# A change to a kernel

A Trainium2 kernel in Tile for eight cores. Each change is traced through the code before it is run; then its result is given, and at the end why.

## The inputs

From the reference program:

~~~python
D_MODEL = 1024
BATCH = 1
SEQ = 1024
DEPTH = 1
GRID_W = 64
CTX_LEN = 256
EPS = 1e-6
N_MOD = 6
D_RNN = 1024
RG_BLOCKS = 8
RG_BLOCK = D_RNN // RG_BLOCKS
CONV_W = 4
CONV_PAD_L = 2
RG_C = 8.0
MLA_HEADS = 8
QK_NOPE = 64
QK_ROPE = 32
V_HEAD = 64
Q_LORA = 256
KV_LORA = 128
ROPE_BASE = 10000.0
ATTN_SCALE = (QK_NOPE + QK_ROPE) ** -0.5
Q_BLOCK = 128
N_BRANCH = 2
N_EXPERTS = 16
CAPACITY_FACTOR = 2
D_EXPERT = 1024
SPLIT_POINTS = (D_RNN, 2 * D_RNN, 2 * D_RNN + Q_LORA, 2 * D_RNN + Q_LORA + KV_LORA, 2 * D_RNN + Q_LORA + KV_LORA + QK_ROPE)
D_IN = 2 * D_RNN + Q_LORA + KV_LORA + QK_ROPE + N_BRANCH * D_MODEL
kernel_name = "hybrid_rglru_mla_ecmoe_diffusion_layer"
~~~

The reference program's inputs, by name, type and shape, before any split over the cores:

~~~text
x: bfloat16 [1, 1024, 1024]
c: bfloat16 [1, 1024]
ctx: bfloat16 [1, 256, 1024]
c_ctx: bfloat16 [1024]
w_ada: bfloat16 [1, 1024, 6144]
b_ada: bfloat16 [1, 6144]
g_norm1: bfloat16 [1, 1024]
g_norm2: bfloat16 [1, 1024]
w_in: bfloat16 [1, 1024, 4512]
conv_w: bfloat16 [1, 4, 1024]
conv_b: bfloat16 [1, 1024]
rg_wa: bfloat16 [1, 2, 8, 128, 128]
rg_ba: bfloat16 [1, 2, 1024]
rg_wx: bfloat16 [1, 2, 8, 128, 128]
rg_bx: bfloat16 [1, 2, 1024]
rg_lambda: bfloat16 [1, 2, 1024]
w_rnn_out: bfloat16 [1, 1024, 1024]
g_q_lora: bfloat16 [1, 256]
w_uq: bfloat16 [1, 256, 768]
g_kv_lora: bfloat16 [1, 128]
w_uk: bfloat16 [1, 128, 512]
w_uv: bfloat16 [1, 128, 512]
g_q_nope: bfloat16 [1, 64]
g_q_rope: bfloat16 [1, 32]
g_k_nope: bfloat16 [1, 64]
g_k_rope: bfloat16 [1, 32]
w_mla_out: bfloat16 [1, 512, 1024]
w_o: bfloat16 [1, 1024, 1024]
w_router: bfloat16 [1, 1024, 16]
w_e_gate: bfloat16 [1, 16, 1024, 1024]
w_e_up: bfloat16 [1, 16, 1024, 1024]
w_e_down: bfloat16 [1, 16, 1024, 1024]
~~~

## The kernel

This version passes the check below.

~~~python
import numpy as np
from concourse import mybir
import concourse.bass as bass
import concourse.kernels.custom_comms.mesh as mesh
from concourse.libnrt import PhysicalAddress, get_dma_mask_from_physical, logical_to_physical_core_id
AF = mybir.ActivationFunctionType
ALU = mybir.AluOpType
AX = mybir.AxisListType
BF = mybir.dt.bfloat16
F16 = mybir.dt.float16
F32 = mybir.dt.float32
U32 = mybir.dt.uint32
RG = [list(range(8))]
A8 = ("core_a", "core_b", "hbm")
SCALE = 96.0 ** -0.5
EPS = 1e-6
def input_shard_spec():
    return {
        "x": (None, A8, None),
        "ctx": (None, A8, None),
        "w_uq": (None, None, A8),
        "w_uk": (None, None, A8),
        "w_uv": (None, None, A8),
        "conv_w": (None, None, A8),
        "conv_b": (None, A8),
        "rg_wa": (None, None, A8, None, None),
        "rg_ba": (None, None, A8),
        "rg_wx": (None, None, A8, None, None),
        "rg_bx": (None, None, A8),
        "rg_lambda": (None, None, A8),
        "w_rnn_out": (None, None, A8),
        "w_mla_out": (None, None, A8),
        "w_e_gate": (None, A8, None, None),
        "w_e_up": (None, A8, None, None),
        "w_e_down": (None, A8, None, None),
    }
def _rope_tables():
    t = np.arange(1024)
    row = (t // 64).astype(np.float64)
    col = (t % 64).astype(np.float64)
    inv = 10000.0 ** (-np.arange(8, dtype=np.float64) / 8)
    ang = np.concatenate([row[:, None] * inv, col[:, None] * inv], axis=1)
    return np.concatenate([np.cos(ang), np.sin(ang)], axis=1).astype(np.float32)
def kernel(tc, ins, outs):
    nc = tc.nc
    out = outs[0]
    V, S, P, T = nc.vector, nc.scalar, nc.gpsimd, nc.tensor
    def gather(o, i, pat="R p f -> S p R f", stream=None):
        mesh.tile_mesh_einops_device(tc, o, i, repeat=pat, replica_groups=RG, stream=stream)
    def a2a(o, i, pat="R p S f -> S p R f"):
        mesh.tile_mesh_einops_device(tc, o, i, rearrange=pat, replica_groups=RG)
    tri = (np.arange(128)[None, :] > np.arange(128)[:, None]).astype(np.float32) * np.float32(1e-30)
    cst_np = np.concatenate([np.eye(128, dtype=np.float32), tri, np.tile(np.arange(128, dtype=np.float32), (128, 1))], axis=1)
    cst_d = nc.inline_tensor(cst_np, name="const_tab")
    rope_d = nc.inline_tensor(_rope_tables(), name="rope_tab")
    pid = nc.sync.partition_id()
    SYNC = mybir.DependencyInfo(mybir.DependencyClass.Sync, mybir.DependencyReason.DATA)
    with (
        tc.sbuf_pool(name="big", bufs=1) as M,
        tc.sbuf_pool(name="cst", bufs=1) as C,
        tc.psum_pool(name="ps", bufs=1) as PS,
    ):
        def pa(dt=F32, name="pa"):
            return PS.tile([128, 512 if dt == F32 else 1024], dt, name=name, tag="a", bufs=5)
        def ps3(name="sps"):
            return PS.tile([128, 3, 512], F32, name=name, tag="S", bufs=1)
        def dma(o, i, eng=None, after=None):
            ins_ = (eng or nc.sync).dma_start(out=o, in_=i)
            if after is not None:
                tc.add_manual_dep(ins_.ins, after.ins.name, SYNC, reason="bandwidth")
            return ins_
        E_cm = tc.sbuf_pool(name="early", bufs=1)
        E = E_cm.__enter__()
        xo = C.tile([128, 1024], BF, name="xo")
        dma(xo[:], ins["x"][0, :, :], S)
        cc = E.tile([128, 2, 8], BF, name="cc")
        dma(cc[:, 0, :], ins["c"][0, :].rearrange("(p k) -> p k", k=8))
        dma(cc[:, 1, :], ins["c_ctx"][:].rearrange("(p k) -> p k", k=8))
        cst = C.tile([128, 384], F32, name="cst")
        idf, tri, iot = cst[:, 0:128], cst[:, 128:256], cst[:, 256:384]
        wad = M.tile([128, 8, 256], BF, name="wad", tag="B4")
        wadb = M.tile([128, 8, 512], BF, name="wadb", tag="B5")
        w_ada = ins["w_ada"][0, :, :].rearrange("(p k) n -> p k n", k=8)
        dma(wad[:], w_ada[:, :, bass.ds(pid * 256, 256)])
        dma(cst[:], cst_d[:, :], S)
        co = E.tile([32, 1024], BF, name="co", tag="gl")
        dma(co[:], ins["ctx"][0, :, :], S)
        vrow = E.tile([32, 128], BF, name="vrow", tag="rt")
        V.memset(vrow[:], 0.0)
        vrowb = E.tile([32, 128], BF, name="vrowb", tag="krs")
        V.memset(vrowb[:], 0.0)
        b_ada = ins["b_ada"][0, :].rearrange("(v n) -> v n", n=128)
        dma(vrow[0:2, :], b_ada[bass.ds(pid * 2, 2), :])
        dma(vrow[2:6, :], b_ada[bass.ds(pid * 4 + 16, 4), :])
        dma(vrow[6:14, :], ins["g_norm1"][0, :].rearrange("(v n) -> v n", n=128), S)
        dma(vrow[14:22, :], ins["g_norm2"][0, :].rearrange("(v n) -> v n", n=128), S)
        dma(vrowb[0:4, :], ins["conv_w"][0, :, :], P)
        dma(vrowb[4:5, :], ins["conv_b"][0:1, :], P)
        dma(vrowb[5:7, :], ins["rg_ba"][0, :, :], P)
        dma(vrowb[7:9, :], ins["rg_bx"][0, :, :], P)
        dma(vrowb[9:11, :], ins["rg_lambda"][0, :, :], P)
        dma(vrowb[11:13, :], ins["g_q_lora"][0, :].rearrange("(a n) -> a n", a=2), P)
        dma(vrowb[13:14, :], ins["g_kv_lora"][0:1, :], P)
        dma(vrowb[14:15, 0:64], ins["g_q_nope"][0:1, :], P)
        dma(vrowb[15:16, 0:64], ins["g_k_nope"][0:1, :], P)
        gkr = E.tile([128, 32], BF, name="gkr")
        dma(gkr[:], ins["g_k_rope"][0:1, :].to_broadcast([128, 32]), P)
        gqr = E.tile([128, 32], BF, name="gqr")
        dma(gqr[:], ins["g_q_rope"][0:1, :].to_broadcast([128, 32]), P)
        w_in = ins["w_in"][0, :, :].rearrange("(k p) n -> p k n", p=128)
        w416 = E.tile([128, 8, 416], BF, name="w416", tag="F4")
        dma(w416[:], w_in[:, :, 2048:2464])
        win = E.tile([128, 4, 8, 128], BF, name="win")
        ENG = mybir.EngineType
        man = tc.manual_schedule(engines={ENG.PE, ENG.Activation, ENG.DVE, ENG.Pool})
        man.__enter__()
        idb = C.tile([128, 128], BF, name="idb")
        idh = C.tile([128, 128], F16, name="idh")
        iot16 = C.tile([128, 128], F16, name="iot16")
        one1 = C.tile([128, 2], F16, name="one1")
        lnhalf = E.tile([128, 2], F32, name="lnhalf")
        gcol = E.tile([128, 2], F32, name="gcol")
        KTh = E.tile([97, 1280], F16, name="KTh")
        KTl = E.tile([96, 1280], F16, name="KTl")
        vaug = E.tile([128, 10, 128], F16, name="vaug")
        qt = M.tile([128, 4096], F32, name="qt", tag="B6")
        qs = qt[:, 0:768].rearrange("p (r d) -> p r d", r=8)
        kn = qt[:, 768:1408].rearrange("p (r d) -> p r d", r=10)
        sqq = qt[:, 1408:2176].rearrange("p (r d) -> p r d", r=8)
        sqk = qt[:, 2176:2816].rearrange("p (r d) -> p r d", r=10)
        qn = qt[:, 2816:3584].rearrange("p (r d) -> p r d", r=8)
        ra = qt[:, 3584:4096].rearrange("p (i r d) -> p i r d", i=4, r=8)
        r4 = qt[:, 1408:1920].rearrange("p (i r d) -> p i r d", i=4, r=8)
        P.memset(KTh[96:97, :], 1.0)
        P.memset(vaug[:, :, 64:128], 1.0)
        V.memset(one1[:], 1.0)
        V.memset(lnhalf[:, 0:1], float(np.log(0.5)))
        V.memset(lnhalf[:, 1:2], float(np.float32(1.0) + np.float32(2.0 ** -23)))
        V.memset(gcol[:, 0:1], SCALE)
        mhalf = C.tile([128, 4], F32, name="mhalf")
        P.memset(mhalf[:], -0.5)
        def rstd(o, ss, n):
            np_, w = ss.shape[0], ss.shape[1]
            P.tensor_scalar(o, ss, 1.0 / n, EPS, op0=ALU.mult, op1=ALU.add)
            P.tensor_tensor(o, o, mhalf[0:np_, 0:w], op=ALU.pow)
        def warm(n):
            wps = PS.tile([128, 512], F32, name="wps", tag="S", bufs=3)
            for _ in range(n):
                T.matmul(wps[:], idb[:], xo[:, 0:512], start=True, stop=True)
        LNEXP = "natural_log_exp_and_others"
        S.preload_act_table_set(LNEXP)
        junk = E.tile([128, 1024], F16, name="junk", tag="H1")
        ss1 = E.tile([128, 1], F32, name="ss1")
        ss2 = E.tile([32, 1], F32, name="ss2")
        rs1 = E.tile([128, 1], F32, name="rs1")
        rs2 = E.tile([32, 1], F32, name="rs2")
        xn = E.tile([128, 1024], F32, name="xn", tag="F2")
        cn = E.tile([32, 1024], F32, name="cn", tag="F3")
        se = E.tile([128, 2, 8], F32, name="se")
        sr = E.tile([128, 2, 8], F32, name="sr")
        sil = E.tile([128, 8, 4], F16, name="sil")
        S.activation(junk[:], xo[:], AF.Square, accum_out=ss1[:])
        S.activation(se[:], cc[:], AF.Exp, scale=-1.0)
        rstd(rs1[:], ss1[:], 1024)
        S.activation(junk[0:32, :], co[:], AF.Square, accum_out=ss2[:])
        rstd(rs2[:], ss2[:], 1024)
        V.tensor_copy(idb[:], idf)
        V.tensor_scalar_add(se[:], se[:], 1.0)
        V.reciprocal(sr[:], se[:])
        V.tensor_mul(se[:], sr[:], cc[:])
        for j in range(2):
            V.tensor_copy(sil[:, :, 2 * j], se[:, j, :])
            V.tensor_sub(sil[:, :, 2 * j + 1], se[:, j, :], sil[:, :, 2 * j])
        V.tensor_scalar_mul(xn[:], xo[:], rs1[:])
        warm(12)
        pv = pa(BF)
        vT = C.tile([128, 54], F32, name="vT")
        T.transpose(pv[:, 0:32], vrow[:, :], idb[0:32, 0:32])
        pm = pa()
        for j in range(2):
            for k in range(8):
                T.matmul(pm[:, 4 * j:4 * j + 4], wad[:, k, 128 * j:128 * j + 128], sil[:, k, :], start=k == 0, stop=k == 7)
        V.tensor_copy(vT[:, 0:22], pv[:, 0:22])
        msA = E.tile([128, 2, 2], F32, name="msA")
        msB = E.tile([128, 4], F32, name="msB")
        V.tensor_reduce(msA[:], pm[:, 0:8].rearrange("p (v j h) -> p v j h", v=2, h=2), axis=AX.X, op=ALU.add)
        t_m = V.tensor_add(msA[:], msA[:], vT[:, 0:2].unsqueeze(2).to_broadcast([128, 2, 2]))
        modA_ = C.tile([128, 8, 2, 2], F32, name="modA_")
        gather(modA_[:].rearrange("p r j l -> p r (j l)"), msA[:].rearrange("p j l -> p (j l)"))
        dma(win[:, 0], w_in[:, :, bass.ds(pid * 128, 128)], after=t_m)
        rope_o = E.tile([128, 32], F32, name="rope_o")
        dma(rope_o[:], rope_d[bass.ds(pid * 128, 128), :], after=t_m)
        rope_a = E.tile([128, 8, 32], F32, name="rope_a")
        dma(rope_a[:], rope_d[:, :].rearrange("(r p) j -> p r j", p=128), after=t_m)
        wuq = E.tile([128, 2, 96], BF, name="wuq")
        dma(wuq[:], ins["w_uq"][0, :, :].rearrange("(a p) n -> p a n", p=128), after=t_m)
        wukv = E.tile([128, 128], BF, name="wukv")
        dma(wukv[:, 0:64], ins["w_uk"][0, :, :], after=t_m)
        dma(wukv[:, 64:128], ins["w_uv"][0, :, :], after=t_m)
        wg = E.tile([128, 4, 128], BF, name="wg")
        dma(wg[:, 0:2, :], ins["rg_wa"][0, :, 0, :, :].rearrange("d i j -> i d j"), after=t_m)
        dma(wg[:, 2:4, :], ins["rg_wx"][0, :, 0, :, :].rearrange("d i j -> i d j"), after=t_m)
        V.tensor_scalar_mul(cn[:], co[:], rs2[:])
        px = []
        for g in range(2):
            p = pa(name="px")
            for k in range(4):
                T.transpose(p[:, 128 * k:128 * k + 128], xn[:, 128 * (4 * g + k):128 * (4 * g + k) + 128], idf)
            px.append(p)
        pc = pa()
        for k in range(8):
            T.transpose(pc[:, 32 * k:32 * k + 32], cn[:, 128 * k:128 * k + 128], idf[0:32, 0:32])
        V.tensor_copy(idh[:], idf)
        V.tensor_copy(iot16[:], iot)
        mA = modA_[:].rearrange("p r j l -> p (r j) l").rearrange("p (v k) l -> p v k l", v=2)
        modA = C.tile([128, 8, 2], F32, name="modA")
        V.scalar_tensor_tensor(modA[:], mA[:, 1], 1.0, vT[:, 6:14].unsqueeze(2).to_broadcast([128, 8, 2]), op0=ALU.add, op1=ALU.mult)
        hT = E.tile([128, 8, 160], F32, name="hT", tag="F1")
        hhi = E.tile([128, 8, 160], F16, name="hhi", tag="H2")
        hlo = E.tile([128, 8, 160], F16, name="hlo", tag="H3")
        xall = M.tile([128, 8, 8, 160], F16, name="xall", tag="B3")
        for g in range(2):
            sl = slice(4 * g, 4 * g + 4)
            pcg = pc[:, 128 * g:128 * g + 128].rearrange("p (k t) -> p k t", k=4)
            for k in (1, 3):
                kk = 4 * g + k
                S.activation(hT[:, kk, 0:128], px[g][:, 128 * k:128 * k + 128], AF.Identity, scale=modA[:, kk, 0:1], bias=mA[:, 0, kk, 0:1])
            V.tensor_mul(hT[:, sl, 128:160], pcg, modA[:, sl, 1:2].to_broadcast([128, 4, 32]))
            V.tensor_add(hT[:, sl, 128:160], hT[:, sl, 128:160], mA[:, 0, sl, 1:2].to_broadcast([128, 4, 32]))
            for k in (0, 2):
                kk = 4 * g + k
                V.tensor_scalar(hT[:, kk, 0:128], px[g][:, 128 * k:128 * k + 128], modA[:, kk, 0:1], mA[:, 0, kk, 0:1], op0=ALU.mult, op1=ALU.add)
        for g in range(2):
            sl = slice(4 * g, 4 * g + 4)
            if g == 0:
                S.copy(hhi[:, sl], hT[:, sl])
                P.tensor_sub(hlo[:, sl], hT[:, sl], hhi[:, sl])
            else:
                V.tensor_copy(hhi[:, sl], hT[:, sl])
                V.tensor_sub(hlo[:, sl], hT[:, sl], hhi[:, sl])
        gather(xall[:].rearrange("p r k t -> p r (k t)"), hhi[:].rearrange("p k t -> p (k t)"))
        warm(6)
        pz = pa()
        pzc = pa()
        for i, hh in enumerate((hhi, hlo)):
            for k in range(8):
                T.matmul(pz[:, 0:416], hh[:, k, 0:128], w416[:, k, :], start=i == 0 and k == 0, stop=i == 1 and k == 7)
        for i, hh in enumerate((hhi, hlo)):
            for k in range(8):
                T.matmul(pzc[0:32, 0:160], hh[:, k, 128:160], w416[:, k, 256:416], start=i == 0 and k == 0, stop=i == 1 and k == 7)
        pvb = pa(BF)
        T.transpose(pvb[:, 0:32], vrowb[:, :], idb[0:32, 0:32])
        zo = E.tile([128, 416], F32, name="zo")
        zc = E.tile([32, 160], F32, name="zc")
        sq = E.tile([128, 3], F32, name="sq")
        sqc = E.tile([32, 2], F32, name="sqc")
        rq = E.tile([128, 3], F32, name="rq")
        rqc = E.tile([32, 2], F32, name="rqc")
        krr = E.tile([128, 32], F32, name="krr")
        rt = E.tile([128, 4, 16], F32, name="rt", tag="rt")
        S.activation(junk[:, 0:256], pz[:, 0:256], AF.Square, scale=256 ** -0.5, accum_out=sq[:, 0:1])
        S.activation(junk[:, 256:384], pz[:, 256:384], AF.Square, scale=128 ** -0.5, accum_out=sq[:, 1:2])
        S.activation(junk[:, 384:416], pz[:, 384:416], AF.Square, scale=32 ** -0.5, accum_out=sq[:, 2:3])
        rstd(rq[:], sq[:], 1.0)
        S.activation(junk[0:32, 512:640], pzc[0:32, 0:128], AF.Square, scale=128 ** -0.5, accum_out=sqc[:, 0:1])
        S.activation(junk[0:32, 640:672], pzc[0:32, 128:160], AF.Square, scale=32 ** -0.5, accum_out=sqc[:, 1:2])
        rstd(rqc[:], sqc[:], 1.0)
        V.tensor_copy(vT[:, 22:54], pvb[:, 0:32])
        for i, (tb, gg) in enumerate(((0, 0), (1, 1), (1, 0), (0, 1))):
            P.tensor_mul(ra[:, i], rope_a[:, :, 16 * tb:16 * tb + 16], gqr[:, 16 * gg:16 * gg + 16].unsqueeze(1).to_broadcast([128, 8, 16]))
        V.tensor_scalar_mul(gcol[0:64, 0:1], vT[0:64, 36:37], SCALE)
        dg = E.tile([128, 4, 128], BF, name="dg", tag="dg")
        for k in range(4):
            V.tensor_scalar_mul(dg[:, k, :], idb[:], vT[:, 22 + k:23 + k])
        V.tensor_scalar_mul(zo[:, 0:256], pz[:, 0:256], rq[:, 0:1])
        V.tensor_scalar_mul(zo[:, 256:384], pz[:, 256:384], rq[:, 1:2])
        V.scalar_tensor_tensor(zo[:, 384:416], pz[:, 384:416], rq[:, 2:3], gkr[:], op0=ALU.mult, op1=ALU.mult)
        P.tensor_mul(rt[:, 0, :], zo[:, 384:400], rope_o[:, 0:16])
        P.tensor_mul(rt[:, 1, :], zo[:, 400:416], rope_o[:, 16:32])
        P.tensor_mul(rt[:, 2, :], zo[:, 384:400], rope_o[:, 16:32])
        P.tensor_mul(rt[:, 3, :], zo[:, 400:416], rope_o[:, 0:16])
        P.tensor_sub(krr[:, 0:16], rt[:, 0, :], rt[:, 1, :])
        P.tensor_add(krr[:, 16:32], rt[:, 2, :], rt[:, 3, :])
        V.tensor_scalar_mul(zc[:, 0:128], pzc[0:32, 0:128], rqc[:, 0:1])
        V.scalar_tensor_tensor(zc[:, 128:160], pzc[0:32, 128:160], rqc[:, 1:2], gkr[0:32, :], op0=ALU.mult, op1=ALU.mult)
        pt1 = pa()
        pt2 = pa()
        for a in range(2):
            T.transpose(pt1[:, 128 * a:128 * a + 128], zo[:, 128 * a:128 * a + 128], idf)
        T.transpose(pt1[:, 256:384], zo[:, 256:384], idf)
        T.transpose(pt1[:, 384:416], zc[:, 0:128], idf[0:32, 0:32])
        T.transpose(pt2[0:32, 128:160], zc[:, 128:160], idf[0:32, 0:32])
        T.transpose(pt2[0:32, 0:128], krr[:], idf)
        cs = E.tile([128, 832], F16, name="cs")
        krs = E.tile([32, 320], F16, name="krs", tag="krs")
        for a in range(2):
            S.activation(cs[:, 128 * a:128 * a + 128], pt1[:, 128 * a:128 * a + 128], AF.Copy, scale=vT[:, 33 + a:34 + a])
        S.activation(cs[:, 512:672], pt1[:, 256:416], AF.Copy, scale=vT[:, 35:36])
        for a in range(2):
            V.scalar_tensor_tensor(cs[:, 256 + 128 * a:384 + 128 * a], pt1[:, 128 * a:128 * a + 128], vT[:, 33 + a:34 + a], cs[:, 128 * a:128 * a + 128], op0=ALU.mult, op1=ALU.subtract)
        V.scalar_tensor_tensor(cs[:, 672:832], pt1[:, 256:416], vT[:, 35:36], cs[:, 512:672], op0=ALU.mult, op1=ALU.subtract)
        call = M.tile([128, 8, 832], F16, name="call", tag="B4")
        gather(call[:], cs[:])
        S.copy(krs[:, 0:160], pt2[0:32, 0:160])
        V.tensor_sub(krs[:, 160:320], pt2[0:32, 0:160], krs[:, 0:160])
        kra = E.tile([96, 8, 320], F16, name="kra", tag="F3")
        gather(kra[64:96, :, :], krs[:, :])
        sp = E.tile([128, 6], F32, name="sp")
        V.tensor_scalar(sp[:, 2:4], vT[:, 31:33], -1.0, 0.0, op0=ALU.mult, op1=ALU.max)
        V.scalar_tensor_tensor(sp[:, 0:2], sp[:, 2:4], 2.0, vT[:, 31:33], op0=ALU.mult, op1=ALU.add)
        S.activation(sp[:, 0:2], sp[:, 0:2], AF.Exp, scale=-1.0)
        S.activation(sp[:, 0:2], sp[:, 0:2], AF.Ln, bias=1.0)
        V.tensor_add(sp[:, 4:6], sp[:, 0:2], sp[:, 2:4])
        sc4 = E.tile([128, 2], F32, name="sc4")
        V.tensor_scalar_mul(sc4[:], sp[:, 4:6], -4.0)
        hb = E.tile([128, 4], F32, name="hb")
        V.tensor_scalar_mul(hb[:, 0:4], vT[:, 27:31], 0.5)
        zr = E.tile([128, 1286], F16, name="zr", tag="H2")
        for a, b in ((0, 2), (1026, 1029), (1285, 1286)):
            V.memset(zr[:, a:b], 0.0)
        for h in range(2):
            p = pa()
            for k in range(8):
                t_z = T.matmul(p[:], win[:, 0, k, :], xall[:, 4 * h:4 * h + 4, k, 0:128], start=k == 0, stop=k == 7)
            S.copy(zr[:, 2 + 512 * h:514 + 512 * h], p[:])
        p = pa()
        for k in range(8):
            T.matmul(p[:, 0:256], win[:, 0, k, :], xall[:, :, k, 128:160], start=k == 0, stop=k == 7)
        S.copy(zr[:, 1029:1285], p[:, 0:256])
        for i, off in ((1, 1024), (2, 2464), (3, 3488)):
            dma(win[:, i], w_in[:, :, bass.ds(pid * 128 + off, 128)], after=t_z)
        dma(wadb[:], w_ada[:, :, bass.ds(pid * 512 + 2048, 512)], after=t_z)
        wrnn = E.tile([128, 8, 128], BF, name="wrnn")
        dma(wrnn[:], ins["w_rnn_out"][0, :, :].rearrange("(r p) n -> p r n", p=128), after=t_z)
        wmla = E.tile([64, 8, 128], BF, name="wmla")
        dma(wmla[:], ins["w_mla_out"][0, :, :].rearrange("(r d) n -> d r n", d=64), after=t_z)
        wrt = C.tile([128, 8, 16], BF, name="wrt")
        dma(wrt[:], ins["w_router"][0, :, :].rearrange("(k p) e -> p k e", p=128), after=t_z)
        xc = E.tile([128, 1280], F16, name="xc", tag="H1")
        SEG = ((0, 512, 0), (512, 512, 512), (1024, 256, 1027))
        for o0, ln, b0 in SEG:
            p = pa()
            for k in range(4):
                T.matmul(p[:, 0:ln], dg[:, k, :], zr[:, b0 + k:b0 + k + ln], start=k == 0, stop=k == 3)
            V.tensor_scalar_add(xc[:, o0:o0 + ln], p[:, 0:ln], vT[:, 26:27])
        tt = E.tile([128, 2, 1280], F16, name="tt", tag="F5")
        av = [E.tile([128, 1280], F32, name=f"a{d}", tag=("F1", "F2")[d]) for d in range(2)]
        def gate(g):
            for o0, ln, b0 in SEG:
                p = pa()
                T.matmul(p[:, 0:ln], wg[:, g, :], xc[:, o0:o0 + ln], start=True, stop=True)
                dst = av[g][:, o0:o0 + ln] if g < 2 else tt[:, g - 2, o0:o0 + ln]
                S.activation(dst, p[:, 0:ln], AF.Tanh, scale=0.5, bias=hb[:, g:g + 1])
        for dst, c0 in ((KTh, 0), (KTl, 160)):
            V.tensor_copy(dst[64:96, 0:1024].rearrange("p (r t) -> p r t", r=8), kra[64:96, :, c0:c0 + 128])
            V.tensor_copy(dst[64:96, 1024:1280].rearrange("p (r t) -> p r t", r=8), kra[64:96, :, c0 + 128:c0 + 160])
        ckc = E.tile([128, 2, 8, 32], F16, name="ckc", tag="dg")
        for lo in range(2):
            V.tensor_copy(ckc[:, lo], call[:, :, 640 + 160 * lo:672 + 160 * lo])
        def kt(tile_, j, np_):
            return tile_[0:np_, 128 * j:128 * j + 128]
        def ck(j, lo):
            b0 = 672 if lo else 512
            if j < 8:
                return call[:, j, b0:b0 + 128]
            return ckc[:, lo, 4 * (j - 8):4 * (j - 8) + 4, :].rearrange("p r t -> p (r t)")
        for g in range(2):
            p = pa()
            for r in range(4):
                for j, (c0, a) in enumerate(((0, 0), (128, 1), (256, 0), (384, 1))):
                    t_q = T.matmul(p[:, 96 * r:96 * r + 96], call[:, 4 * g + r, c0:c0 + 128], wuq[:, a, :], start=j == 0, stop=j == 3)
            pr4 = p[:, 0:384].rearrange("p (r d) -> p r d", r=4)
            S.activation(sqq[:, 4 * g:4 * g + 4, :], pr4, AF.Square)
            V.tensor_copy(qs[:, 4 * g:4 * g + 4, :], pr4)
        for g, (j0, nj) in enumerate(((0, 4), (4, 4), (8, 2))):
            p = pa()
            for j in range(nj):
                T.matmul(p[:, 128 * j:128 * j + 128], ck(j0 + j, 0), wukv[:], start=True, stop=False)
                T.matmul(p[:, 128 * j:128 * j + 128], ck(j0 + j, 1), wukv[:], start=False, stop=True)
            pv_ = p[:, 0:128 * nj].rearrange("p (j d) -> p j d", j=nj)
            S.activation(sqk[:, j0:j0 + nj, :], pv_[:, :, 0:64], AF.Square)
            V.tensor_copy(kn[:, j0:j0 + nj, :], pv_[:, :, 0:64])
            S.copy(vaug[:, j0:j0 + nj, 0:64], pv_[:, :, 64:128])
        wo = M.tile([128, 8, 1024], BF, name="wo", tag="B0")
        wo_src = ins["w_o"][0, :, :].rearrange("(r p) n -> p r n", p=128)
        for q in range(4):
            dma(wo[:, 2 * q:2 * q + 2, :], wo_src[:, 2 * q:2 * q + 2, :], after=t_q)
        wex = {}
        def load_expert(nm, e, tag, after=None):
            t = M.tile([128, 8, 1024], BF, name=f"we_{nm}{e}", tag=tag)
            src = ins["w_e_" + nm][0, e, :, :].rearrange("(k p) n -> p k n", p=128)
            for q in range(4):
                dma(t[:, 2 * q:2 * q + 2, :], src[:, 2 * q:2 * q + 2, :], after=after)
            wex[nm, e] = t
        load_expert("gate", 0, "B1", t_q)
        load_expert("up", 0, "B2", t_q)
        load_expert("down", 0, "B5", t_q)
        gl = E.tile([128, 1024], F16, name="gl", tag="gl")
        tg = E.tile([128, 2, 1024], F16, name="tg")
        def gate_proj(w, h):
            dst = gl[:] if w == 1 else tg[:, w - 2]
            p = pa()
            for k in range(8):
                T.matmul(p[:], win[:, w, k, :], xall[:, 4 * h:4 * h + 4, k, 0:128], start=k == 0, stop=k == 7)
            S.activation(dst[:, 512 * h:512 * h + 512], p[:], AF.Gelu_apprx_tanh if w == 1 else AF.Tanh, scale=1.0 if w == 1 else 0.5)
        st = E.tile([128, 26], F32, name="st")
        rst = E.tile([128, 26], F32, name="rst")
        V.tensor_reduce(st[:, 16:26], sqk[:], axis=AX.X, op=ALU.add)
        V.tensor_reduce(st[:, 0:8], sqq[:, :, 0:64], axis=AX.X, op=ALU.add)
        V.tensor_reduce(st[:, 8:16], sqq[:, :, 64:96], axis=AX.X, op=ALU.add)
        V.tensor_scalar_mul(st[:, 8:16], st[:, 8:16], 2.0)
        U32 = mybir.dt.uint32
        nt = E.tile([128, 26], F32, name="nt")
        V.tensor_scalar(st[:], st[:], 1.0 / 64, EPS, op0=ALU.mult, op1=ALU.add)
        V.tensor_scalar(nt[:].bitcast(U32), st[:].bitcast(U32), 1, None, op0=ALU.logical_shift_right)
        V.tensor_scalar(rst[:].bitcast(U32), nt[:].bitcast(U32), -1, 0x5F3759DF, op0=ALU.mult, op1=ALU.add)
        for _ in range(3):
            V.tensor_mul(nt[:], rst[:], rst[:])
            V.tensor_mul(nt[:], nt[:], st[:])
            V.tensor_scalar(nt[:], nt[:], -0.5, 1.5, op0=ALU.mult, op1=ALU.add)
            V.tensor_mul(rst[:], rst[:], nt[:])
        bv = [E.tile([128, 1280], F32, name=f"b{d}", tag=("F3", "F4")[d]) for d in range(2)]
        def coef_u(d):
            V.scalar_tensor_tensor(tt[:, d, :], tt[:, d, :], 1.0, xc[:], op0=ALU.add, op1=ALU.mult)
        def coef(d):
            S.activation(av[d][:], av[d][:], AF.Exp, scale=sc4[:, d:d + 1], bias=sc4[:, d:d + 1])
            P.tensor_mul(bv[d][:], av[d][:], av[d][:])
        def coef2(d):
            S.activation(bv[d][:], bv[d][:], AF.Ln, scale=-1.0, bias=lnhalf[:, 1:2])
            S.activation(bv[d][:], bv[d][:], AF.Exp, scale=0.5, bias=lnhalf[:, 0:1])
            P.tensor_mul(bv[d][:], tt[:, d, :], bv[d][:])
        S.preload_act_table(AF.Gelu_apprx_tanh)
        gate(0)
        gate(1)
        gate_proj(1, 0)
        gate_proj(1, 1)
        S.preload_act_table_set("exp_and_others")
        V.tensor_mul(kn[:], kn[:], rst[:, 16:26].unsqueeze(2).to_broadcast([128, 10, 64]))
        V.tensor_mul(qn[:, :, 0:64], qs[:, :, 0:64], rst[:, 0:8].unsqueeze(2).to_broadcast([128, 8, 64]))
        V.tensor_mul(qs[:, :, 64:96], qs[:, :, 64:96], rst[:, 8:16].unsqueeze(2).to_broadcast([128, 8, 32]))
        x1 = qs[:, :, 64:80]
        x2 = qs[:, :, 80:96]
        V.tensor_mul(r4[:, 0], x1, ra[:, 0])
        V.tensor_mul(r4[:, 1], x2, ra[:, 1])
        V.tensor_mul(r4[:, 2], x1, ra[:, 2])
        V.tensor_mul(r4[:, 3], x2, ra[:, 3])
        V.tensor_sub(qn[:, :, 64:80], r4[:, 0], r4[:, 1])
        V.tensor_add(qn[:, :, 80:96], r4[:, 2], r4[:, 3])
        QTh = E.tile([97, 1024], F16, name="QTh")
        QTl = E.tile([96, 1024], F16, name="QTl")
        for g, (j0, nj) in enumerate(((0, 4), (4, 4), (8, 2))):
            p = pa()
            for j in range(nj):
                T.transpose(p[0:64, 128 * j:128 * j + 128], kn[:, j0 + j, :], idf)
            o1, o2 = KTh[0:64, 128 * j0:128 * (j0 + nj)], KTl[0:64, 128 * j0:128 * (j0 + nj)]
            pi = p[0:64, 0:128 * nj]
            S.activation(o1, pi, AF.Copy, scale=vT[0:64, 37:38])
            V.scalar_tensor_tensor(o2, pi, vT[0:64, 37:38], o1, op0=ALU.mult, op1=ALU.subtract)
        gate(2)
        for g in range(2):
            p = pa()
            for r in range(4):
                T.transpose(p[0:96, 128 * r:128 * r + 128], qn[:, 4 * g + r, :], idf)
            sl = slice(512 * g, 512 * g + 512)
            S.activation(QTh[0:96, sl], p[0:96, :], AF.Copy, scale=gcol[0:96, 0:1])
            V.scalar_tensor_tensor(QTl[:, sl], p[0:96, :], gcol[0:96, 0:1], QTh[0:96, sl], op0=ALU.mult, op1=ALU.subtract)
        nm = E.tile([128, 8, 97], F16, name="nm", tag="H3")
        P.memset(nm[:], 0.0)
        n3 = E.tile([128, 8, 3], F32, name="n3")
        def s_block(b):
            for i, (k0, kl) in enumerate(((0, 512), (512, 512), (1024, 256))):
                sps = PS.tile([128, 512], F32, name="sps", tag="S", bufs=3)
                T.matmul(sps[:, 0:kl], QTh[0:96, 128 * b:128 * b + 128], KTh[0:96, k0:k0 + kl], start=True, stop=True)
                V.tensor_reduce(n3[:, b, i:i + 1], sps[:, 0:kl], axis=AX.X, op=ALU.max)
        def s_row(h):
            sl = slice(4 * h, 4 * h + 4)
            V.tensor_reduce(nm[:, sl, 96], n3[:, sl, :], axis=AX.X, op=ALU.max, negate=True)
            p = pa(F16)
            for r in range(4):
                T.transpose(p[0:97, 128 * r:128 * r + 128], nm[:, 4 * h + r, :], idh[:])
            V.tensor_copy(QTh[96:97, 512 * h:512 * h + 512], p[96:97, 0:512])
        G2 = C.tile([128, 8], F32, name="G2")
        mb = C.tile([128, 2, 1024], F16, name="mb")
        mB16 = C.tile([128, 4, 8], F16, name="mB16")
        def mod_rows(i, v):
            p = pa(F16)
            for k in range(8):
                T.transpose(p[:, 128 * k:128 * k + 128], mB16[:, v, k:k + 1].to_broadcast([128, 128]), idh[:])
            V.tensor_copy(mb[:, i, :], p[:])
        s_block(0)
        coef(0)
        gate(3)
        s_block(1)
        coef(1)
        gate_proj(2, 0)
        s_block(2)
        gate_proj(2, 1)
        s_block(3)
        gate_proj(3, 0)
        s_row(0)
        coef_u(0)
        coef_u(1)
        gate_proj(3, 1)
        S.preload_act_table_set(LNEXP)
        pm = pa()
        for j in range(4):
            for k in range(8):
                T.matmul(pm[:, 2 * j:2 * j + 2], wadb[:, k, 128 * j:128 * j + 128], sil[:, k, 0:2], start=k == 0, stop=k == 7)
        V.tensor_reduce(msB[:], pm[:, 0:8].rearrange("p (v h) -> p v h", h=2), axis=AX.X, op=ALU.add)
        V.tensor_add(msB[:], msB[:], vT[:, 2:6])
        modB_ = C.tile([128, 8, 4], F32, name="modB_")
        gather(modB_[:], msB[:])
        mB = modB_[:].rearrange("p r j -> p (r j)").rearrange("p (v k) -> p v k", v=4)
        def scan(d):
            a, b = av[d], bv[d]
            if d == 0:
                V.tensor_tensor_scan(b[:, 1024:1280], a[:, 1024:1280], b[:, 1024:1280], 0.0, op0=ALU.mult, op1=ALU.add)
                V.tensor_tensor_scan(b[:, 0:1024], a[:, 0:1024], b[:, 0:1024], b[:, 1279:1280], op0=ALU.mult, op1=ALU.add)
            else:
                V.tensor_tensor_scan(b[:, 1024:1280][:, ::-1], a[:, 1024:1280][:, ::-1], b[:, 1024:1280][:, ::-1], 0.0, op0=ALU.mult, op1=ALU.add)
                V.tensor_tensor_scan(b[:, 0:1024][:, ::-1], a[:, 0:1024][:, ::-1], b[:, 0:1024][:, ::-1], b[:, 1024:1025], op0=ALU.mult, op1=ALU.add)
        atall = M.tile([64, 8, 1024], F16, name="atall", tag="B4")
        mer = E.tile([128, 1024], F16, name="mer", tag="H1")
        mall = C.tile([128, 8, 128], F16, name="mall")
        wos = wo[:].bitcast(F16)
        def attend(h, extra):
            sl = slice(512 * h, 512 * h + 512)
            o = pa(name="o_acc")
            prs = []
            for j in range(12):
                if j < 10:
                    p = pa()
                    T.matmul(p[:], kt(KTh, j, 97), QTh[:, sl], start=True, stop=False)
                    T.matmul(p[:], kt(KTh, j, 96), QTl[:, sl], start=False, stop=False)
                    T.matmul(p[:], kt(KTl, j, 96), QTh[0:96, sl], start=False, stop=True)
                    pr = E.tile([128, 512], F16, name="pr", bufs=4)
                    S.activation(pr[:], p[:], AF.Exp)
                    prs.append(pr)
                if j >= 2:
                    T.matmul(o[:], vaug[:, j - 2, :], prs[j - 2][:], start=j == 2, stop=j == 11)
                for f in extra.get(j, ()):
                    f()
            lg = E.tile([64, 512], F32, name="lg", tag="F1")
            S.activation(lg[:], o[64:128, :], AF.Ln)
            S.activation(lg[:], lg[:], AF.Exp, scale=-1.0)
            ao = E.tile([64, 512], F16, name="ao", bufs=2)
            V.tensor_mul(ao[:], o[0:64, :], lg[:])
            gather(atall[:, :, sl], ao[:])
        rnn = E.tile([128, 1024], F16, name="rnn", tag="H2")
        rnall = M.tile([128, 8, 1024], F16, name="rnall", tag="B3")
        def rnn_out():
            V.tensor_add(bv[0][:, 0:1024], bv[0][:, 0:1024], bv[1][:, 0:1024])
            V.tensor_mul(rnn[:], bv[0][:, 0:1024], gl[:])
            gather(rnall[:], rnn[:])
        def wo_scale(r):
            (P if r in (1, 4, 7) else V).tensor_mul(wos[:, r, :], wo[:, r, :], mb[:, 0, :])
        def mod_prep():
            V.tensor_copy(mB16[:], mB)
            V.tensor_scalar_mul(mB16[:, 0, :], mB[:, 0, :], 0.5)
            V.scalar_tensor_tensor(G2[:], mB[:, 2, :], 1.0, vT[:, 14:22], op0=ALU.add, op1=ALU.mult)
        attend(0, {
            0: [lambda: s_block(4), lambda: coef2(0)],
            1: [lambda: s_block(5)],
            2: [lambda: s_block(6), lambda: coef2(1)],
            3: [lambda: s_block(7)],
            5: [lambda: s_row(1), lambda: scan(0)],
            6: [mod_prep],
            7: [lambda: scan(1)],
        })
        rnn_out()
        pmA = E.tile([128, 1024], F32, name="pmA", tag="F5")
        def merge(h, g, first):
            w, src = ((wrnn, rnall), (wmla, atall))[g]
            sl = slice(512 * h, 512 * h + 512)
            p = pa()
            for r in range(8):
                T.matmul(p[:], w[:, r, :], src[:, r, sl], start=r == 0, stop=r == 7)
            if first:
                V.scalar_tensor_tensor(pmA[:, sl], tg[:, g, sl], 1.0, p[:], op0=ALU.add, op1=ALU.mult)
            else:
                t2 = E.tile([128, 512], F32, name="t2", tag="F2")
                V.scalar_tensor_tensor(t2[:], tg[:, g, sl], 1.0, p[:], op0=ALU.add, op1=ALU.mult)
                V.tensor_add(mer[:, sl], t2[:], pmA[:, sl])
        wr32 = C.tile([128, 8, 16], F32, name="wr32")
        gw = C.tile([128, 8, 16], F32, name="gw")
        lc = C.tile([128, 16], F32, name="lc")
        def router_prep():
            V.tensor_copy(wr32[:], wrt[:])
            V.tensor_mul(gw[:], wr32[:], G2[:].unsqueeze(2).to_broadcast([128, 8, 16]))
        def router_const():
            p = pa()
            for k in range(8):
                T.matmul(p[:, 0:16], mB[:, 1, k:k + 1].to_broadcast([128, 128]), wr32[:, k, :], start=k == 0, stop=k == 7)
            V.tensor_copy(lc[:], p[:, 0:16])
        load_expert("gate", 1, "B6", t_q)
        attend(1, {
            4: [lambda: mod_rows(0, 0)],
            6: [lambda: [wo_scale(r) for r in range(8)]],
            7: [lambda: mod_rows(1, 3)],
            8: [router_prep],
        })
        merge(0, 1, True)
        merge(0, 0, False)
        merge(1, 0, True)
        merge(1, 1, False)
        a2a(mall[:], mer[:].rearrange("p (s t) -> p s t", s=8))
        router_const()
        warm(5)
        E_cm.__exit__(None, None, None)
        L_cm = tc.sbuf_pool(name="late", bufs=1)
        L = L_cm.__enter__()
        xwp = []
        xw = L.tile([128, 1024], F32, name="xw")
        xwT = L.tile([128, 8, 128], F32, name="xwT", tag="xwT")
        sqT = L.tile([128, 8, 128], F32, name="sqT", tag="rowx1")
        ones = L.tile([128, 1], F32, name="ones")
        V.memset(ones[:], 1.0)
        for g in range(2):
            p = pa()
            for k in range(4):
                kk = 4 * g + k
                dst = p[:, 128 * k:128 * k + 128]
                T.matmul(dst, xo[:, 128 * kk:128 * kk + 128], idb[:], start=True, stop=False)
                for r in range(8):
                    T.matmul(dst, wos[:, r, 128 * kk:128 * kk + 128], mall[:, r, :], start=False, stop=r == 7)
            p4 = p[:].rearrange("p (k t) -> p k t", k=4)
            V.tensor_copy(xwT[:, 4 * g:4 * g + 4, :], p4)
            S.activation(sqT[:, 4 * g:4 * g + 4, :], p4, AF.Square)
        pl = pa()
        for k in range(8):
            T.matmul(pl[:, 0:16], xwT[:, k, :], gw[:, k, :], start=k == 0, stop=k == 7)
        pq = pa()
        for k in range(8):
            T.matmul(pq[:, 0:1], sqT[:, k, :], ones[:], start=k == 0, stop=k == 7)
        ss3 = L.tile([128, 1], F32, name="ss3")
        V.tensor_copy(ss3[:], pq[:, 0:1])
        rs3 = L.tile([128, 1], F32, name="rs3")
        rstd(rs3[:], ss3[:], 1024)
        xn2 = L.tile([128, 1024], F16, name="xn2", tag="xn2")
        for g in range(2):
            pw = pa()
            sl = slice(512 * g, 512 * g + 512)
            T.matmul(pw[:], idb[:], xo[:, sl], start=True, stop=False)
            for r in range(8):
                T.matmul(pw[:], mall[:, r, :], wos[:, r, sl], start=False, stop=r == 7)
            xwp.append(pw)
        lgt = L.tile([128, 16], F32, name="lgt")
        V.scalar_tensor_tensor(lgt[:], pl[:, 0:16], rs3[:], lc[:], op0=ALU.mult, op1=ALU.add)
        mx = L.tile([128, 1], F32, name="mx")
        V.tensor_reduce(mx[:], lgt[:], axis=AX.X, op=ALU.max, negate=True)
        sm = L.tile([128, 1], F32, name="sm")
        S.activation(lgt[:], lgt[:], AF.Exp, bias=mx[:], accum_out=sm[:])
        V.reciprocal(sm[:], sm[:])
        aff = L.tile([128, 8, 2], F32, name="aff")
        V.tensor_scalar_mul(aff[:].rearrange("p s e -> p (s e)"), lgt[:], sm[:])
        afa = L.tile([128, 8, 2], F32, name="afa")
        a2a(afa[:], aff[:])
        for g in range(2):
            sl = slice(512 * g, 512 * g + 512)
            S.activation(xn2[:, sl], xwp[g][:], AF.Copy, scale=rs3[:])
            V.tensor_copy(xw[:, sl], xwp[g][:])
        h2a = M.tile([128, 8, 1024], F16, name="h2a", tag="B4")
        gather(h2a[:], xn2[:])
        af16 = L.tile([128, 2, 8, 2], F16, name="af16")
        O = {}
        rxs = {}
        Gss = {}
        def rows(e):
            rx = L.tile([128, 2048], F32, name=f"rowx{e}", tag=f"rowx{e}")
            rxs[e] = rx
            for g in range(2):
                p = pa()
                for k in range(4):
                    T.transpose(p[:, 128 * k:128 * k + 128], afa[:, 4 * g + k, e:e + 1].to_broadcast([128, 128]), idf)
                S.copy(rx[:, 1024 + 512 * g:1536 + 512 * g], p[:])
        def greater(e):
            rx = rxs[e]
            Gs = L.tile([128, 8, 1024], F16, name="G", bufs=2)
            Gss[e] = Gs
            dd = L.tile([128, 8, 128], F32, name="dd", tag="xwT")
            for g in range(2):
                V.tensor_scalar(rx[:, 512 * g:512 * g + 512], rx[:, 1024 + 512 * g:1536 + 512 * g], float(1.0 - 2.0 ** -24), -1e-38, op0=ALU.mult, op1=ALU.add)
                bs = slice(4 * g, 4 * g + 4)
                rv = rx[:, 1024 + 512 * g:1536 + 512 * g].rearrange("p (b t) -> p b t", b=4)
                P.tensor_sub(dd[:, bs, :], rv, afa[:, bs, e:e + 1].to_broadcast([128, 4, 128]))
                P.tensor_sub(dd[:, bs, :], dd[:, bs, :], tri.unsqueeze(1).to_broadcast([128, 4, 128]))
            def diag(g):
                bs = slice(4 * g, 4 * g + 4)
                V.tensor_scalar(Gs[:, bs, 896:1024], dd[:, bs, :], 0.0, None, op0=ALU.is_lt)
            for b in range(8):
                d1 = 128 * b + 128
                if b in (4, 6):
                    diag((b - 4) // 2)
                t_g = V.tensor_scalar(Gs[:, b, 0:896], rx[:, d1:d1 + 896], afa[:, b, e:e + 1], None, op0=ALU.is_lt)
                if b == 0:
                    t_o[0] = t_g
        def ranks(e):
            V.tensor_copy(af16[:, e, :, 0], afa[:, :, e])
            V.tensor_sub(af16[:, e, :, 1], afa[:, :, e], af16[:, e, :, 0])
            Gs = Gss[e]
            rks = L.tile([128, 8], F32, name="rks", bufs=2)
            rk16 = L.tile([128, 8], F16, name="rk16", bufs=2)
            for h, bl in enumerate((range(0, 6), range(6, 8))):
                rk = PS.tile([128, 512], F32, name="rk", tag="S", bufs=3)
                for i in range(8):
                    for b in bl:
                        x0 = (128 * i - 128 * b - 128) % 1024
                        T.matmul(rk[:, i:i + 1], Gs[:, b, x0:x0 + 128], one1[:, 0:1], start=b == bl[0], stop=b == bl[-1])
                if h == 0:
                    V.tensor_copy(rks[:], rk[:, 0:8])
                else:
                    V.tensor_add(rk16[:], rks[:], rk[:, 0:8])
            o = L.tile([128, 8, 128], F16, name=f"O{e}")
            V.tensor_tensor(o[:], iot16[:].unsqueeze(1).to_broadcast([128, 8, 128]), rk16[:].unsqueeze(2).to_broadcast([128, 8, 128]), op=ALU.is_equal)
            O[e] = o
        def pick(e):
            xgT = L.tile([128, 8, 128], F16, name=f"xgT{e}")
            for g in range(2):
                p = pa()
                for k in range(4):
                    for b in range(8):
                        T.matmul(p[:, 128 * k:128 * k + 128], h2a[:, b, 128 * (4 * g + k):128 * (4 * g + k) + 128], O[e][:, b, :], start=b == 0, stop=b == 7)
                for k in range(4):
                    kk = 4 * g + k
                    if e == 0 or k % 2:
                        S.activation(xgT[:, kk, :], p[:, 128 * k:128 * k + 128], AF.Identity, scale=G2[:, kk:kk + 1], bias=mB[:, 1, kk:kk + 1])
                    else:
                        V.tensor_scalar(xgT[:, kk, :], p[:, 128 * k:128 * k + 128], G2[:, kk:kk + 1], mB[:, 1, kk:kk + 1], op0=ALU.mult, op1=ALU.add)
            return xgT
        OTa, gv = [], []
        hidT = [L.tile([128, 8, 128], F16, name=f"hidT{e}", tag=("xwT", "hidT1")[e]) for e in range(2)]
        def expert_up(e, xgT, g):
            pgt = pa()
            pup = pa()
            for w, p in (("gate", pgt), ("up", pup)):
                for f in range(4):
                    c0 = 512 * g + 128 * f
                    for k in range(8):
                        T.matmul(p[:, 128 * f:128 * f + 128], wex[w, e][:, k, c0:c0 + 128], xgT[:, k, :], start=k == 0, stop=k == 7)
            sg = L.tile([128, 512], F16, name="sg", bufs=2)
            S.activation(sg[:], pgt[:], AF.Silu)
            V.tensor_mul(hidT[e][:, 4 * g:4 * g + 4, :].rearrange("p k t -> p (k t)"), sg[:], pup[:])
        def scatter_prep(e):
            p = pa(F16)
            for b in range(8):
                T.transpose(p[:, 128 * b:128 * b + 128], O[e][:, b, :], idh[:])
            ot = L.tile([128, 1024], F16, name=f"OT{e}", tag=("xn2", "OT1")[e])
            S.copy(ot[:], p[:])
            ota = L.tile([128, 8, 128], F16, name=f"OTa{e}", tag=f"rowx{e}")
            a2a(ota[:], ot[:].rearrange("p (s t) -> p s t", s=8))
            OTa.append(ota)
            p = pa()
            for b in range(8):
                T.matmul(p[:, 0:2], O[e][:, b, :], af16[:, e, b, :], start=b == 0, stop=b == 7)
            gp = L.tile([128, 2], F32, name=f"gp{e}")
            V.tensor_copy(gp[:], p[:, 0:2])
            g1 = L.tile([128, 1], F32, name=f"gv{e}")
            V.tensor_add(g1[:], gp[:, 0:1], gp[:, 1:2])
            gv.append(g1)
        t_o = [None]
        warm(8)
        rows(0)
        greater(0)
        load_expert("up", 1, "B3", t_o[0])
        load_expert("down", 1, "B0", t_o[0])
        S.preload_act_table(AF.Silu)
        rows(1)
        ranks(0)
        greater(1)
        xg0 = pick(0)
        scatter_prep(0)
        expert_up(0, xg0, 0)
        ranks(1)
        expert_up(0, xg0, 1)
        scatter_prep(1)
        ya = [M.tile([128, 8, 1024], F16, name=f"ya{e}", tag=("B1", "B2")[e]) for e in range(2)]
        def down(e, c0, n, sem=None):
            p = pa()
            for k in range(8):
                T.matmul(p[:, 0:n], hidT[e][:, k, :], wex["down", e][:, k, c0:c0 + n], start=k == 0, stop=k == 7)
            y_ = L.tile([128, 512], F16, name="y", bufs=4)
            V.scalar_tensor_tensor(y_[:, 0:n], p[:, 0:n], gv[e][:], mb[:, 1, c0:c0 + n], op0=ALU.mult, op1=ALU.mult)
            dst = ya[e][:, :, c0:c0 + n]
            if sem is None:
                gather(dst, y_[:, 0:n])
            else:
                inc = cx.remote_dma_broadcast_einops(dst, y_[:, 0:n], remote_sem=sem, repeat="R p f -> S p R f")
                cx.wait_inc(sem, inc, acquire=[dst])
        xg1 = pick(1)
        down(0, 0, 512)
        down(0, 512, 512)
        oall = M.tile([128, 4, 8, 256], BF, name="oall", tag="B5")
        P.memset(oall[:], 0.0)
        expert_up(1, xg1, 0)
        expert_up(1, xg1, 1)
        outv = out[0, :, :].rearrange("(r p) d -> p r d", p=128)
        fob = L.tile([128, 1024], BF, name="fob", tag="junk3")
        acc = [PS.tile([128, 512], F32, name="acc", tag="S", bufs=3) if q < 3 else pa(name="acc") for q in range(4)]
        def scatter(e, q):
            for r in range(8):
                T.matmul(acc[q][:, 0:256], OTa[e][:, r, :], ya[e][:, r, 256 * q:256 * q + 256], start=e == 0 and r == 0, stop=e == 1 and r == 7)
        cx_cm = tc.collective(replica_groups=RG, shared_outs=[ya[1][:], oall[:]], sems=8)
        cx = cx_cm.__enter__()
        scatter(0, 0)
        for q in range(4):
            down(1, 256 * q, 256, cx.sems[q])
        for q in range(4):
            sl = slice(256 * q, 256 * q + 256)
            dst = acc[q][:, 0:256]
            if q < 3:
                scatter(0, q + 1)
            scatter(1, q)
            V.tensor_add(fob[:, sl], xw[:, sl], dst)
        man.__exit__(None, None, None)
        for arm in tc.SwitchCoreId([ENG.Pool], n=256):
            base, rank = arm.logical - arm.logical % 8, arm.logical % 8
            phys = [logical_to_physical_core_id(base + r, arm.node_id_4, trn_type="TRN2") for r in range(8)]
            masks = [get_dma_mask_from_physical(p, phys[0]) for p in phys]
            to = PhysicalAddress.from_phys(phys[0])
            for q in range(4):
                cx.remote_dma(oall[:, q, rank, :], fob[:, 256 * q:256 * q + 256], remote_sem=cx.sems[4 + q], pid=to.pnc, routing_id=to.rid, dma_engine_mask=masks[rank])
            if rank == 0:
                for q in range(4):
                    cx.wait_inc(cx.sems[4 + q], sum(m.bit_count() for m in masks), acquire=[oall[:, q]])
        cx_cm.__exit__(None, None, None)
        for q in range(4):
            dma(outv[:, :, 256 * q:256 * q + 256], oall[:, q])
        L_cm.__exit__(None, None, None)
~~~

## The check

Each version is built for the chip and then run in the instruction-level simulator with its race detector on. The run must end, and the outputs must be finite and agree with the reference within bounds. A version can fail by a data race, a semaphore race, a deadlock, NaN or inf, wrong values, a read of memory that it has not written, or a refusal by the build. The simulator fills memory that was never written with NaN and refuses most reads of bytes that still belong to an earlier tile. Tile gives a tile its slot at its first write; tiles of one tag take their slots in the order in which the code first writes them, while other ready work may be reordered; a deadlock over slots is found when the kernel is built. The race detector takes semaphore waits and drains, with what follows from them, as order. Queue order serves between TensorE's matmuls and transposes, except in the row-tile case below; on another engine it does not order a compute instruction's write after an earlier compute instruction's read, whatever the distance. It also counts as data races, when nothing orders them, two engines on one PSUM bank and 32-partition quadrant, reads included; two matmuls from different row tiles of one tiling mode into one bank and quadrant; and two Pool instructions in which different Q7 cores both read or both write the same 16 partitions, the cores being counted from each operand's start partition. A wait on an engine's compute instruction covers its earlier compute instructions. Most reads of SBUF or PSUM bytes last written under another tensor's name are refused, padding included.

## Change 1, to the kernel above

~~~diff
--- before.py
+++ after.py
@@ -609,41 +609,34 @@
         E_cm.__exit__(None, None, None)
         L_cm = tc.sbuf_pool(name="late", bufs=1)
         L = L_cm.__enter__()
-        xwp = []
         xw = L.tile([128, 1024], F32, name="xw")
+        ssp = L.tile([128, 2], F32, name="ssp")
+        junk3 = L.tile([128, 1024], F16, name="junk3", tag="junk3")
         xwT = L.tile([128, 8, 128], F32, name="xwT", tag="xwT")
-        sqT = L.tile([128, 8, 128], F32, name="sqT", tag="rowx1")
-        ones = L.tile([128, 1], F32, name="ones")
-        V.memset(ones[:], 1.0)
-        for g in range(2):
-            p = pa()
-            for k in range(4):
-                kk = 4 * g + k
-                dst = p[:, 128 * k:128 * k + 128]
-                T.matmul(dst, xo[:, 128 * kk:128 * kk + 128], idb[:], start=True, stop=False)
-                for r in range(8):
-                    T.matmul(dst, wos[:, r, 128 * kk:128 * kk + 128], mall[:, r, :], start=False, stop=r == 7)
-            p4 = p[:].rearrange("p (k t) -> p k t", k=4)
-            V.tensor_copy(xwT[:, 4 * g:4 * g + 4, :], p4)
-            S.activation(sqT[:, 4 * g:4 * g + 4, :], p4, AF.Square)
-        pl = pa()
-        for k in range(8):
-            T.matmul(pl[:, 0:16], xwT[:, k, :], gw[:, k, :], start=k == 0, stop=k == 7)
-        pq = pa()
-        for k in range(8):
-            T.matmul(pq[:, 0:1], sqT[:, k, :], ones[:], start=k == 0, stop=k == 7)
-        ss3 = L.tile([128, 1], F32, name="ss3")
-        V.tensor_copy(ss3[:], pq[:, 0:1])
-        rs3 = L.tile([128, 1], F32, name="rs3")
-        rstd(rs3[:], ss3[:], 1024)
-        xn2 = L.tile([128, 1024], F16, name="xn2", tag="xn2")
         for g in range(2):
             pw = pa()
             sl = slice(512 * g, 512 * g + 512)
             T.matmul(pw[:], idb[:], xo[:, sl], start=True, stop=False)
             for r in range(8):
-                T.matmul(pw[:], mall[:, r, :], wos[:, r, sl], start=False, stop=r == 7)
-            xwp.append(pw)
+                t_w = T.matmul(pw[:], mall[:, r, :], wos[:, r, sl], start=False, stop=r == 7)
+            V.tensor_copy(xw[:, sl], pw[:])
+            S.activation(junk3[:, sl], pw[:], AF.Square, accum_out=ssp[:, g:g + 1])
+        for g in range(2):
+            p = pa()
+            for k in range(4):
+                T.transpose(p[:, 128 * k:128 * k + 128], xw[:, 128 * (4 * g + k):128 * (4 * g + k) + 128], idf)
+            if g:
+                S.copy(xwT[:, 4 * g:4 * g + 4, :], p[:].rearrange("p (k t) -> p k t", k=4))
+            else:
+                V.tensor_copy(xwT[:, 4 * g:4 * g + 4, :], p[:].rearrange("p (k t) -> p k t", k=4))
+        ss3 = L.tile([128, 1], F32, name="ss3")
+        V.tensor_add(ss3[:], ssp[:, 0:1], ssp[:, 1:2])
+        rs3 = L.tile([128, 1], F32, name="rs3")
+        rstd(rs3[:], ss3[:], 1024)
+        xn2 = L.tile([128, 1024], F16, name="xn2", tag="xn2")
+        pl = pa()
+        for k in range(8):
+            T.matmul(pl[:, 0:16], xwT[:, k, :], gw[:, k, :], start=k == 0, stop=k == 7)
         lgt = L.tile([128, 16], F32, name="lgt")
         V.scalar_tensor_tensor(lgt[:], pl[:, 0:16], rs3[:], lc[:], op0=ALU.mult, op1=ALU.add)
         mx = L.tile([128, 1], F32, name="mx")
@@ -655,10 +648,7 @@
         V.tensor_scalar_mul(aff[:].rearrange("p s e -> p (s e)"), lgt[:], sm[:])
         afa = L.tile([128, 8, 2], F32, name="afa")
         a2a(afa[:], aff[:])
-        for g in range(2):
-            sl = slice(512 * g, 512 * g + 512)
-            S.activation(xn2[:, sl], xwp[g][:], AF.Copy, scale=rs3[:])
-            V.tensor_copy(xw[:, sl], xwp[g][:])
+        S.activation(xn2[:], xw[:], AF.Copy, scale=rs3[:])
         h2a = M.tile([128, 8, 1024], F16, name="h2a", tag="B4")
         gather(h2a[:], xn2[:])
         af16 = L.tile([128, 2, 8, 2], F16, name="af16")
@@ -784,13 +774,12 @@
             if sem is None:
                 gather(dst, y_[:, 0:n])
             else:
-                inc = cx.remote_dma_broadcast_einops(dst, y_[:, 0:n], remote_sem=sem, repeat="R p f -> S p R f")
+                inc = cx.remote_dma_broadcast_einops(dst, y_[:, 0:n], remote_sem=sem, local_sem=cx.sems[8], repeat="R p f -> S p R f")
                 cx.wait_inc(sem, inc, acquire=[dst])
         xg1 = pick(1)
         down(0, 0, 512)
         down(0, 512, 512)
-        oall = M.tile([128, 4, 8, 256], BF, name="oall", tag="B5")
-        P.memset(oall[:], 0.0)
+        oall = h2a[:].bitcast(BF)
         expert_up(1, xg1, 0)
         expert_up(1, xg1, 1)
         outv = out[0, :, :].rearrange("(r p) d -> p r d", p=128)
@@ -799,7 +788,7 @@
         def scatter(e, q):
             for r in range(8):
                 T.matmul(acc[q][:, 0:256], OTa[e][:, r, :], ya[e][:, r, 256 * q:256 * q + 256], start=e == 0 and r == 0, stop=e == 1 and r == 7)
-        cx_cm = tc.collective(replica_groups=RG, shared_outs=[ya[1][:], oall[:]], sems=8)
+        cx_cm = tc.collective(replica_groups=RG, shared_outs=[ya[1][:], oall], sems=9)
         cx = cx_cm.__enter__()
         scatter(0, 0)
         for q in range(4):
@@ -818,11 +807,11 @@
             masks = [get_dma_mask_from_physical(p, phys[0]) for p in phys]
             to = PhysicalAddress.from_phys(phys[0])
             for q in range(4):
-                cx.remote_dma(oall[:, q, rank, :], fob[:, 256 * q:256 * q + 256], remote_sem=cx.sems[4 + q], pid=to.pnc, routing_id=to.rid, dma_engine_mask=masks[rank])
+                cx.remote_dma(oall[:, rank, 256 * q:256 * q + 256], fob[:, 256 * q:256 * q + 256], remote_sem=cx.sems[4 + q], pid=to.pnc, routing_id=to.rid, dma_engine_mask=masks[rank])
             if rank == 0:
                 for q in range(4):
-                    cx.wait_inc(cx.sems[4 + q], sum(m.bit_count() for m in masks), acquire=[oall[:, q]])
+                    cx.wait_inc(cx.sems[4 + q], sum(m.bit_count() for m in masks), acquire=[oall[:, :, 256 * q:256 * q + 256]])
         cx_cm.__exit__(None, None, None)
         for q in range(4):
-            dma(outv[:, :, 256 * q:256 * q + 256], oall[:, q])
+            dma(outv[:, :, 256 * q:256 * q + 256], oall[:, :, 256 * q:256 * q + 256])
         L_cm.__exit__(None, None, None)
~~~

### Trace

1. The diff, hunk by hunk.
- Hunk 1: drops `xwp`, `sqT`, `ones`, `pq` and the direct transposed matmuls. Adds `ssp` [128,2] F32 and `junk3` F16 (tag "junk3"). Now `xw` is copied from `pw`, squares accumulate into `ssp`, and `xwT` comes from PE transposes.
- Hunk 2: `xn2` is made from `xw` in one ACT instruction instead of from held PSUM tiles.
- Hunk 3: the broadcasts of `down(1, ...)` get `local_sem=cx.sems[8]`. `oall` becomes `h2a[:].bitcast(BF)`, and its B5 tile and memset go.
- Hunk 4: `shared_outs=[ya[1][:], oall]`, `sems=9`.
- Hunk 5: `oall` is indexed `[:, rank, 256q..]` and `[:, :, 256q..]`.

2. PSUM tags. `pa` has five buffers. At the join come `pw` g=0, `pw` g=1, `p` g=0, `p` g=1 and `pl`: five tiles, each with readers issued soon after. `pw` g=0 is read by `V.tensor_copy(xw[:, sl], pw[:])` and `S.activation(junk3[:, sl], pw[:], AF.Square, ...)`. Could DVE and ACT be in one bank together? That pair would be a collision by the Trainium skill's PSUM page. Both reads are of one tile, and bank-level tracking serializes two engines in one bank, so ACT follows DVE. The next `pa` after `pl` is in `rows(0)`, and its predecessor in the slot needs only ACT and DVE reads already issued. Formerly `xwp` held two slots past `pl`; now nothing does. No slot cycle under the manual order.

3. Accumulation groups. `pw` g: one start at `idb @ xo` over 512 columns, then r=0..7, with stop at r=7. Each group owns its bank. `p` holds four fp32 transposes at columns 0, 128, 256 and 384; nothing accumulates, so clearing bits between them is harmless. `pl` is unchanged.

4. Meaning of the transposes. `pw[t, n]` = xo[t,n] + sum of mall(r)^T wos(r), so `xw` is [token, channel]. The transpose of columns 128(4g+k) gives channel-by-token, written to `xwT[:, 4g+k, :]`. The removed code computed the same [channel, token] block. For g=1, k=3 the slice is 896:1024, the last one. `pl` = xwT^T gw matches before. An fp32 input with fp32 `idf` into an fp32 PSUM tile is the form already used for `xn`. Values stay fp32, which matters because the ranks depend on close logits.

5. Sum of squares. `ssp[:, 0:1]` and `[:, 1:2]` are written by accumulators at g=0 and 1 before `V.tensor_add(ss3, ...)`. The ACT page says the accumulator adds the fp32 results, so the F16 `junk3` output does not round it. Every byte of `ssp` is written before it is read. `rstd` takes `ss3` with shape [128,1], and `mhalf[0:128, 0:1]` fits.

6. `junk3` and `fob` share a tag: both are 2048 bytes with one buffer. `fob` is first written in the last scatter loop, long after the squares. `rowx1` loses its first user and is first taken by `rows(1)`, so no predecessor is needed. `xwT` goes on to `dd` and later `hidT0`, with reads by `pl` before `dd`.

7. Space. L gains `ssp` (one small padded line) and loses `ones` (the same). "junk3" was already charged for `fob`, and rowx1 is sized by the 8192-byte row. B5 stays 16384 through `we_down0`. Net growth is 0 bytes, so the total of the passing code stands.

8. `S.activation(xn2[:], xw[:], AF.Copy, scale=rs3[:])` reads all of `xw`, both halves written by DVE. `xw` is later read by `V.tensor_add(fob...)` and never overwritten. Legal and ordered.

9. The alias. `h2a` is [128, 8, 1024] F16, and the BF view keeps the shape at 16384 bytes. Is it still read when rank r writes into it? Its readers are `pick(0)` and `pick(1)`, PE instructions. `xg1 = pick(1)` comes before `tc.collective(... shared_outs=[..., oall])`. Peers' writes wait on the ready signal of this collective, which depends on earlier accesses to the shared outputs; the view names the same tensor, so PE's reads are included. No later `h2a` reader exists: `expert_up(1, xg1, ...)` reads `xgT1`. B4 has no later tenant.

10. Indices on the last leg. Rank 0, q=0 writes `oall[:, 0, 0:256]`; rank 3, q=2 writes `[:, 3, 512:768]`; rank 7, q=3 writes `[:, 7, 768:1024]`. The source is [128,256] BF and so is the destination. The blocks are disjoint and cover all 8x1024 columns. `outv[:, :, 256q..]` is [128, 8, 256], equal to `oall[:, :, 256q..]`. Rank 0 waits for the sum of mask bits on `cx.sems[4 + q]`, acquiring exactly those columns.

11. Ranks other than 0. With the memset gone, is unwritten memory stored? `gather(h2a[:], xn2[:])` filled all bytes on every rank under the same tensor. Those ranks output f16 patterns read as bf16: 1.0 (0x3C00) becomes about 0.008, and even 0x7BFF is finite as bf16. Previously they stored zeros, which is not the answer either, so only rank 0's output can be the compared one. Neither NaN nor an unwritten read follows.

12. `local_sem=cx.sems[8]`. Index 8 is valid with nine semaphores, and it overlaps neither 0..3 nor 4..7. Four broadcasts increment it locally, and no printed wait reads it. Could a source be overwritten early as a result? The `y` tiles run in order: down(0) takes slots 0 and 1, down(1) q=0,1 takes 2 and 3, and q=2,3 takes 0 and 1 again, after gathers that are tracked normally. None of the four broadcast sources is reused. Could one wait be met by different increments? No wait exists on index 8. What remains is the clearing of index 8 against a late increment. The lines that free these semaphores are not printed, and the Trainium skill does not say.

13. Remaining data waits: `cx.wait_inc(sem, inc, acquire=[dst])` on `sems[q]` is unchanged and still guards `ya[1]` before `scatter(1, q)`.

14. Weighing. The norm and router part is equivalent and ordered. The riskiest new access is the remote write into rank 0's `h2a`, closed by `shared_outs=[ya[1][:], oall]` coming after `pick(1)`. The unwaited `sems[8]` is the one remaining doubt, and it would show as a semaphore race. The forecast is a pass.

Verdict before the run: it passes the check (chance of passing: 73 in 100).

### Result

The version failed with a semaphore race.

~~~text
concourse.bass_interp.WorkerRaceCondition: Worker process crashed during simulation: 2 (exit code 1), 3 (exit code 1), 4 (exit code 1), 5 (exit code 1), 6 (exit code 1), 8 (exit code 1)
Worker 2 raised bass_rust.SemaphoreRace: Pool (I-6467) clears semaphore 107:collective_6_88 from 96 to 0 but is not ordered after these increments of it, which may then land after it:
Pool (I-2057) (incremented it to 48)
Pool (I-2070) (incremented it to 64)
Pool (I-2083) (incremented it to 80)
Pool (I-2096) (incremented it to 96)
(The other workers' errors are in this exception's `raised`, and on stderr.)
~~~

## Trying a fix

Step 12 found it. The increments to 48, 64, 80 and 96 are likely the four `down(1, ...)` broadcasts on `local_sem=cx.sems[8]`; the clear is I-6467. The first 32 is unexplained. Dropping the argument removes the unannounced counts; no line needs them.

~~~diff
--- before.py
+++ after.py
@@ -775,5 +775,5 @@
                 gather(dst, y_[:, 0:n])
             else:
-                inc = cx.remote_dma_broadcast_einops(dst, y_[:, 0:n], remote_sem=sem, local_sem=cx.sems[8], repeat="R p f -> S p R f")
+                inc = cx.remote_dma_broadcast_einops(dst, y_[:, 0:n], remote_sem=sem, repeat="R p f -> S p R f")
                 cx.wait_inc(sem, inc, acquire=[dst])
         xg1 = pick(1)
@@ -789,5 +789,5 @@
             for r in range(8):
                 T.matmul(acc[q][:, 0:256], OTa[e][:, r, :], ya[e][:, r, 256 * q:256 * q + 256], start=e == 0 and r == 0, stop=e == 1 and r == 7)
-        cx_cm = tc.collective(replica_groups=RG, shared_outs=[ya[1][:], oall], sems=9)
+        cx_cm = tc.collective(replica_groups=RG, shared_outs=[ya[1][:], oall], sems=8)
         cx = cx_cm.__enter__()
         scatter(0, 0)
~~~

The four broadcasts return to the call of the passing kernel, and the eight remaining semaphores each carry announced counts, so no unannounced local increment meets the clear. Space is unchanged. The risk is a fault hidden behind this one, chiefly rank 0's stores from the `h2a` view or the rebuilt norm; both read sound, and the failed run reached the last collective's exit. A pass is likely. Chance of passing: 88 in 100.

The patched version passed the check.

The run confirms that without `local_sem` and the ninth semaphore the race is gone; the two edits were not tested apart, and the patched version was not run on a chip. It cures the fault: slot 8 and its unannounced increments no longer exist. It gives up only the named local count. "The failed run reached the last collective's exit" is a guess: the message names the clear, not its place.

## Why change 1 failed

A `wait_inc` declares that a count will arrive on its slot, and of the counts on a collective's slots only declared ones are waited for, by dependents and at the kernel's end. `cx.wait_inc(sem, inc, acquire=[dst])` declares the remote count alone, so a named local slot needs a declaration of its own. Before the change the broadcasts named no `local_sem`, and there was no slot 8 to clear.

On a chip no harm within this run is shown by the code or message: no printed wait reads slot 8 and no source is rewritten.

The trace in hindsight. Step 12 reached the place and left it. It took "no printed wait reads it" as reassurance, then named the clearing of index 8 "against a late increment" and set it aside because the freeing lines are not printed. Step 14 rightly said that it would show as a semaphore race, but ranked it as a mere doubt and forecast a pass.

Step 12 wrote "No wait exists on index 8" and named the clear, but neither step joined the two: with no announced count, nothing orders slot 8's increments before the clear. In the printed code slots 0 to 3 have `cx.wait_inc(sem, inc, ...)` and slots 4 to 7 have `cx.wait_inc(cx.sems[4 + q], ...)`, but slot 8, fed by four sends, has no announcement. Whether the clear stands at the collective's exit or at the kernel's tail is not settled by the message. The data reasoning, that no broadcast source is reused, holds, but it answers only the overwriting question.

To carry over. When a change hands a send a new `local_sem`, check that the counts of all its sends are announced by `wait_inc` on that slot, one by one or as a sum, even if the source buffer is never rewritten; an increment that is not announced, and that nothing else orders before the clear of the semaphore, races with it.
